# A change to a kernel

A Trainium2 kernel in Tile. Each change is traced through the code before it is run; then its result is given, and at the end why.

## The inputs

From the reference program:

~~~python
D_MODEL = 1024
BATCH = 1
SEQ = 1024
DEPTH = 1
DEC_BATCH = 8
DEC_SEQ = 1
PAST_LEN = 8192
PAGE_SIZE = 128
LRU_WIDTH = D_MODEL
LRU_BLOCKS = 16
LRU_BLOCK = LRU_WIDTH // LRU_BLOCKS
CONV_W = 4
LRU_C = 8.0
N_HEADS = 16
N_KV = 4
HEAD_DIM = D_MODEL // N_HEADS
GROUP = N_HEADS // N_KV
WINDOW = 128
Q_W = N_HEADS * HEAD_DIM
KV_W = N_KV * HEAD_DIM
N_MEM = 256
N_XHEADS = 4
XHEAD_DIM = D_MODEL // N_XHEADS
XW = N_XHEADS * XHEAD_DIM
N_BRANCH = 3
D_FF = -(-8 * D_MODEL // (3 * 256)) * 256
LN_EPS = 1e-5
ALPHA = (2 * DEPTH) ** 0.25
BETA = (8 * DEPTH) ** -0.25
COL_WIDTHS = (LRU_WIDTH, LRU_WIDTH, Q_W, KV_W, KV_W, XW, N_BRANCH * D_MODEL)
SPLIT_IDX = [int(c) for c in np.cumsum(COL_WIDTHS)[:-1]]
IN_COLS = int(sum(COL_WIDTHS))
kernel_name = "hybrid_rglru_swa_memxattn_decode_step"
_drawn_inputs = setup_inputs
def setup_inputs(seed: int = 0) -> dict:
    key = jax.random.key(seed)
    ks = iter(jax.random.split(key, 40))
    nrm = lambda shape, s=1.0: jax.random.normal(next(ks), shape, jnp.float32) * s
    L = DEPTH
    a_init = jax.random.uniform(next(ks), (L, LRU_WIDTH), jnp.float32, 0.9, 0.999)
    return {
        "x_prompt": nrm((BATCH, SEQ, D_MODEL)),
        "x_sample": nrm((DEC_BATCH, DEC_SEQ, D_MODEL)),
        "state_conv": nrm((L, DEC_BATCH, CONV_W - 1, LRU_WIDTH)),
        "state_h": nrm((L, DEC_BATCH, LRU_WIDTH)),
        "cache_win_k": nrm((L, DEC_BATCH, WINDOW, N_KV, HEAD_DIM)),
        "cache_win_v": nrm((L, DEC_BATCH, WINDOW, N_KV, HEAD_DIM)),
        "cache_mem_k": nrm((L, DEC_BATCH, N_MEM, N_XHEADS, XHEAD_DIM)),
        "cache_mem_v": nrm((L, DEC_BATCH, N_MEM, N_XHEADS, XHEAD_DIM)),
        "mem_prompt": nrm((BATCH, N_MEM, D_MODEL)),
        "w_mem_kv": nrm((L, D_MODEL, 2 * XW), D_MODEL ** -0.5),
        "w_in": nrm((L, D_MODEL, IN_COLS), D_MODEL ** -0.5),
        "b_gates": nrm((L, N_BRANCH, D_MODEL), 0.02),
        "conv_w": nrm((L, CONV_W, LRU_WIDTH), CONV_W ** -0.5),
        "conv_b": nrm((L, LRU_WIDTH), 0.02),
        "lru_wa": nrm((L, LRU_BLOCKS, LRU_BLOCK, LRU_BLOCK), LRU_BLOCK ** -0.5),
        "lru_ba": nrm((L, LRU_WIDTH), 0.02),
        "lru_wx": nrm((L, LRU_BLOCKS, LRU_BLOCK, LRU_BLOCK), LRU_BLOCK ** -0.5),
        "lru_bx": nrm((L, LRU_WIDTH), 0.02),
        "lru_lambda": jnp.log(a_init) - jnp.log1p(-a_init),
        "sinks": nrm((L, N_HEADS), 0.5),
        "w_branch": nrm((L, N_BRANCH, D_MODEL, D_MODEL), D_MODEL ** -0.5),
        "w_out": nrm((L, D_MODEL, D_MODEL), BETA * D_MODEL ** -0.5),
        "ln1_g": 1.0 + nrm((L, D_MODEL), 0.02),
        "ln1_b": nrm((L, D_MODEL), 0.02),
        "w_gate_up": nrm((L, D_MODEL, 2 * D_FF), D_MODEL ** -0.5),
        "w_down": nrm((L, D_FF, D_MODEL), BETA * D_FF ** -0.5),
        "ln2_g": 1.0 + nrm((L, D_MODEL), 0.02),
        "ln2_b": nrm((L, D_MODEL), 0.02),
    }
def setup_inputs(seed=0):
    import zlib
    import numpy as np
    out = dict(_drawn_inputs(seed))
    spreads = {}
    factors = {'b_gates': 37.608,
     'lru_ba': 8.0,
     'lru_bx': 7.369,
     'sinks': 30.685,
     'ln1_g': 2.716,
     'ln1_b': 2.797,
     'ln2_g': 7.88,
     'ln2_b': 8.752}
    for name, (base, spread) in spreads.items():
        noise = np.random.default_rng([zlib.crc32(name.encode()), seed]).standard_normal(out[name].shape)
        drawn = base * np.exp(spread * noise) if base else spread * noise
        out[name] = __import__('jax').numpy.asarray(drawn.astype(out[name].dtype))
    for name, factor in factors.items():
        out[name] = (out[name] * factor).astype(out[name].dtype)
    return out
~~~

## The kernel

This version passes the check below. Parts that the changes do not touch are left out, as marked.

~~~python
import math
from collections import deque
from contextlib import ExitStack
from functools import partial
from itertools import accumulate, chain
import concourse.bass as bass
import concourse.tile as tile
from concourse import mybir
F32 = mybir.dt.float32
F32R = mybir.dt.float32r
AF = mybir.ActivationFunctionType
ALU = mybir.AluOpType
# ... lines 13 to 29 left out
NA = 384
# ... lines 31 to 67 left out
V_BG, V_CW, V_CB, V_BA, V_BX, V_LAM = 0, 24, 56, 64, 72, 80
V_G1, V_B1, V_G2, V_B2, V_SNK, V_SNKD, V_EPS, V_N = 88, 96, 104, 112, 120, 136, 137, 138
class Builder:
# ... lines 71 to 73 left out
        self.io = io
# ... lines 75 to 88 left out
    def split_scaled(self, hi, lo, src, scale):
        nc = self.nc
        nc.scalar.mul(hi, src, scale)
        nc.vector.scalar_tensor_tensor(lo, src, scale, hi.bitcast(F32), op0=ALU.mult, op1=ALU.subtract)
# ... lines 93 to 122 left out
    def branch_rows(self, br, c):
        act = self.act.setdefault(br, [[None] * 3 for _ in range(KT)])
        t0, n = CH[c]
        for k in range(KT):
# ... lines 127 to 130 left out
            queue = self.nc.gpsimd if br != "c" and c < 2 else self.nc.sync
            queue.dma_start(lo.bitcast(F32), self.scr[br][:, k, t0:t0 + n])
# ... lines 133 to 152 left out
    def setup(self):
        nc, ctx, tc, io = self.nc, self.ctx, self.tc, self.io
        self.cst = ctx.enter_context(tc.tile_pool(name="cst", bufs=1))
# ... lines 156 to 159 left out
        self.vec = self.cst.tile([P, V_N], F32, name="vec")
        nc.vector.memset(self.ones.bitcast(F32), 1.0 / D)
        self.shift = self.cst.tile([P, P], F32R, name="shift")
        nc.vector.memset(self.shift.bitcast(F32), -1.0 / 256)
        idle = self.bank("o", "idle")[:, :P]
        for _ in range(WARM):
            nc.tensor.matmul(idle, self.ones, self.ones, start=True, stop=True)
    def load_consts(self):
        nc, io = self.nc, self.io
        nc.sync.dma_start(self.ident, io["cst"][:, 0:P])
    def zt(self, name):
        return self.z.tile([P, T], F32, tag="z", name=name, bufs=9)
    def opening(self):
        nc, io, tc = self.nc, self.io, self.tc
        for j in range(4 * len(T_ROOMS)):
            self.tp.tile([P, 4, QS], F32R, tag=f"t{j}", name=f"troom{j}", bufs=1)
        self.ts = [[None] * 7, [None] * 7]
        self.xraw, self.xt, x = {}, {}, {}
        w = {}
        def weight(u, m):
            src = io["win"][36 + 2 * u + m]
            held = u and self.t_room(4, m, f"w{u}{m}")
            for e in range(2):
                n = 512 - (u + m + e == 0) * 384
                raw = self.half_raw(src[:, e * 512:e * 512 + n], n, f"wo{u}{m}{e}")
                if u:
                    hi, lo = (a.rearrange("p k n -> p (k n)")[:, e * 512:(e + 1) * 512] for a in held)
                else:
                    hi, lo = self.half_pair(f"wo{u}{m}{e}_")
                self.split(hi[:, :n], lo[:, :n], raw[:, :n])
                if n < 512:
                    yield
                    nc.sync.dma_start(raw[:, n:], src[:, n:512])
                    self.split(hi[:, n:], lo[:, n:], raw[:, n:])
                yield [(hi[:, i:i + P], lo[:, i:i + P]) for i in range(0, 512, P)]
        def piece(q, kh, parts=(4,)):
            th, p = q // 2, q % 2
            raw = self.zt(f"x{kh}{q}")
            src = io["xQ"][kh, q]
            i = {(0, 0): 0, (1, 0): 3, (1, 1): 5}.get((kh, th))
            hi, lo = self.t_room(6 if i is None else i, p, f"t{kh}{q}")
            self.xraw[kh, th, p] = raw
            x[kh, q] = hi, lo
            if i is not None:
                self.ts[p][i] = hi, lo
            for n, k in zip(parts, accumulate(parts, initial=0)):
                cut = slice(k * QN, (k + n) * QN)
                self.x_loaded = nc.sync.dma_start(raw[:, cut], src[:, cut]).ins
                self.split(hi[:, k:k + n, :QN], lo[:, k:k + n, :QN], raw[:, cut].rearrange("p (k n) -> p k n", n=QN))
                yield
        def bank(q, u, m):
            return self.bank(("mm", "s", "t")[(2 * u + m) % 3], f"uo{u}{m}_{q}")[:, :QN]
        def rows(q, kh):
            return [tuple(a[:, k, :QN] for a in x[kh, q]) for k in range(4)]
        def gated(q, u, m, ps):
            t = self.w1.tile([P, QN], F32, tag=("p1s", "p5s")[m], name=f"uot{u}{m}_{q}", bufs=2)
            g = 2 * u + m
            nc.scalar.activation(t, ps, AF.Tanh, bias=self.hbg[:, g:g + 1], scale=0.5)
            nc.sync.dma_start(self.scr["g"][:, g, q * QN:(q + 1) * QN], t)
        def products(q, u):
            for m in range(2):
                ps = bank(q, u, m)
                self.mm3(ps, list(zip(w[u, m], rows(q, 0) + rows(q, 1))))
                gated(q, u, m, ps)
        def half(ps, kh, ws):
            for k, ((sh, sl), (xh, xl)) in enumerate(zip(ws, rows(0, kh))):
                mm = partial(nc.tensor.matmul, ps, skip_group_check=kh > 0)
                mm(sh, xh, start=kh + k == 0, stop=False)
                mm(sh, xl, start=False, stop=False)
                mm(sl, xh, start=False, stop=k == 3)
        tiles = [(u, m) for u in OPENING for m in range(2)]
        self.hbg = self.cst.tile([P, 24], F32, name="hbg")
        made = {t: weight(*t) for t in tiles}
        ps, firsts = {}, {}
        for kh in range(2):
            for n, t in enumerate(tiles):
                xs = piece(0, kh, (1, 1, 2) if kh == 0 else (2, 2)) if n == 0 else ()
                if n + kh == 0:
                    next(made[t])
                    next(xs)
                ws = next(made[t])
# ... lines 241 to 249 stand in the diff
                    gated(0, *t, ps[t])
                else:
                    firsts[t] = ws
        for q in PIECES[1:]:
            for kh in range(2):
                list(piece(q, kh))
        with tc.issue_after(self.x_loaded):
            self.load_consts()
            self.load_lru()
        for u in OPENING:
            products(PIECES[1], u)
        for p in range(2):
            self.x_sums(p)
            for u in OPENING:
                products(PIECES[2 + p], u)
    def t_room(self, i, p, name):
        at = 4 * T_ROOMS.index(i) + 2 * p
        return [self.tp.tile([P, 4, QS], F32R, tag=f"t{at + e}", name=f"{name}{x}", bufs=1) for e, x in enumerate("hl")]
    def x_keep(self, i, p, src, sign=1.0):
        hi, lo = self.t_room(i, p, f"ts{i}{p}")
        self.ts[p][i] = hi, lo
        src = src.rearrange("p (k n) -> p k n", k=4)
        split = self.split if sign > 0 else partial(self.split_scaled, scale=sign)
        split(hi[:, :, :QN], lo[:, :, :QN], src)
    def x_sums(self, p):
        nc = self.nc
        x = lambda kh, th: self.xraw[kh, th, p]
        def both(name, a, b, op=ALU.subtract):
            self.xt[name, p] = self.zt(f"{name}_{p}")
            nc.vector.tensor_tensor(self.xt[name, p], a, b, op)
            return self.xt[name, p]
        self.x_keep(1, p, both("t1", x(0, 0), x(0, 1)))
        t3 = both("t3", x(1, 1), x(0, 1))
        t2 = both("t2", t3, x(0, 0), ALU.add)
        self.x_keep(2, p, t2, -1.0)
        both("t4", t2, x(1, 0))
    def fast_load(self, u, src0, src1):
        h = D // 2
        st = {"raw": [[None, None], [None, None]], "u": u}
        def load(*halves):
            for j, e in halves:
                src = (src0, src1)[j]
                st["raw"][j][e] = self.half_raw(src[:, e * h:(e + 1) * h], h, f"ur{u}_{j}{e}")
        st["load"] = load
        return st
    def fast_quarter(self, st, i):
        nc, ((a11, a12), (a21, a22)), u = self.nc, st["raw"], st["u"]
        if i in (1, 2, 4, 5):
            src = self.ws.tile([P, D // 2], F32, tag="sum", name=f"us{u}_{i}", bufs=self.sums)
            a, b = {1: (a21, a22), 2: (st.get(1), a11), 4: (a11, a21), 5: (st.get(2), a12)}[i]
            nc.vector.tensor_add(src, a, b)
            st[i] = src
        else:
            src = {0: a11, 3: a12, 6: a22}[i]
        hi, lo = self.half_pair(f"u{u}_{i}")
        self.split(hi, lo, src)
        st["q", i] = hi, lo
    def fast_product(self, st, i, p, ts, ps, opens):
        nc = self.nc
        sh, sl = st["q", i]
        th, tl = ts[p][i]
        mm = partial(nc.tensor.matmul, ps, skip_group_check=not opens)
        for k in range(4):
            w, xh, xl = slice(k * P, (k + 1) * P), th[:, k, :QN], tl[:, k, :QN]
            mm(sh[:, w], xh, start=opens and k == 0, stop=False)
            mm(sh[:, w], xl, start=False, stop=False)
            self.last_mm = mm(sl[:, w], xh, start=False, stop=k == 3).ins
    def fast_step(self, st, i, ts, finish):
        nc, u = self.nc, st["u"]
        cols = lambda th, p: slice(HT * th + QN * p, HT * th + QN * (p + 1))
        small = lambda tag, p: self.w1.tile([P, QN], F32, tag=tag, name=f"{tag}{u}_{p}", bufs=2)
        if i == 3:
            st["za"] = self.zt(f"za{u}")
        if i == 4:
            st["zb"] = self.zt(f"zb{u}")
        for p in range(2):
            if i == 0:
                st["b", p] = self.bank("mm", f"ub{u}_{p}")[:, :QN]
            elif i == 1:
                st["d", p] = self.bank("t", f"ud{u}_{p}")[:, :QN]
            elif i == 3:
# ... lines 331 to 337 left out
            elif i == 3:
                self.last_vec = nc.vector.tensor_add(st["za"][:, cols(0, p)], c, st["s", 0, p]).ins
            elif i == 4:
                self.last_vec = nc.vector.scalar_tensor_tensor(st["zb"][:, cols(1, p)], b, -1.0, st["s", 1, p],
                                                               op0=ALU.mult, op1=ALU.subtract).ins
            elif i == 5:
# ... lines 344 to 357 left out
        nc, io, tc = self.nc, self.io, self.tc
# ... lines 359 to 399 left out
    def spill(self, z, m, name, scale):
# ... lines 401 to 403 left out
        nc.scalar.mul(hp.bitcast(F32R), zp, scale)
        nc.vector.scalar_tensor_tensor(zp.bitcast(F32R), zp, scale, hp, op0=ALU.mult, op1=ALU.subtract)
# ... lines 406 to 408 left out
        nc, io = self.nc, self.io
# ... lines 410 to 429 left out
        nc, io = self.nc, self.io
# ... lines 431 to 438 left out
        nc, io = self.nc, self.io
# ... lines 440 to 479 left out
    def mem_scores(self, h, half, q, mk):
        nc = self.nc
        out = []
        for pr in range(2):
# ... lines 484 to 493 left out
            for u in range(2):
                nc.scalar.activation(p[:, u * 256:(u + 1) * 256], s[:, u * 256:(u + 1) * 256], AF.Exp,
                                     bias=st[:, u:u + 1], scale=1.0, accum_out=st[:, 2 + u:3 + u])
# ... lines 497 to 566 left out
    def win_scores(self, kv, ops, b):
# ... lines 568 to 578 left out
        for pr in range(2):
# ... lines 580 to 585 left out
            for u in range(2):
                g = 2 * pr + u
                nc.vector.tensor_tensor_reduce(pg[g], s[:, u * 256:u * 256 + n], msk, 1.0, snk[:, g:g + 1],
                                               ALU.add, ALU.min, st[:, g:g + 1])
        for g in range(4):
            x = p[:, g, :n + 1]
            nc.scalar.activation(x, x, AF.Exp, bias=st[:, g:g + 1], scale=-1.0, accum_out=st[:, 4 + g:5 + g])
# ... lines 593 to 612 left out
    def win_values(self, kv, vs, b, pp):
# ... lines 614 to 623 left out
        for i in range(2):
            dst = self.scr["s"][:, 2 * kv + i, b * P:(b + 1) * P].rearrange("(e d) t -> d e t", e=2)
            nc.sync.dma_start(dst, ob[:, i * 256:(i + 1) * 256].rearrange("p (e t) -> p e t", e=2))
# ... lines 627 to 646 left out
    def product(self, step, br, m, c, wb, gate):
# ... lines 648 to 651 left out
        dst = self.M[m][:, t0:t0 + n]
        if step == 0:
            nc.vector.scalar_tensor_tensor(dst, t, 1.0, ps, op0=ALU.add, op1=ALU.mult)
            return
        self.last_vec = nc.vector.scalar_tensor_tensor(t, t, 1.0, ps, op0=ALU.add, op1=ALU.mult).ins
        nc.vector.tensor_add(dst, dst, t)
        if step == 2:
            hi, lo = self.hl(m, t0, n)
            self.split(hi, lo, dst)
            self.merged[m][c] = (hi, lo)
    def branch(self, step, br):
# ... lines 663 to 666 left out
        for m, c in order:
            if br == "a" and m == 0 and c:
                self.load_branch(br, c)
            elif (br, m, c) in ROWS_AT:
# ... lines 671 to 681 left out
    def lru_consts(self):
        nc = self.nc
        lam = self.vec[:, V_LAM:V_LAM + KT]
# ... lines 685 to 689 left out
        nc.vector.tensor_scalar_mul(self.nsnk, self.vec[:, V_SNK:V_SNK + 16], -1.0)
        nc.vector.tensor_scalar_mul(self.hba, self.vec[:, V_BA:V_BA + 8], 0.5)
        nc.vector.tensor_scalar_mul(self.hbx, self.vec[:, V_BX:V_BX + 8], 0.5)
        nc.vector.scalar_tensor_tensor(t, lam, -1.0, lam, op0=ALU.mult, op1=ALU.max)
        nc.scalar.activation(e, t, AF.Exp, scale=-1.0)
# ... lines 695 to 703 left out
        nc.vector.tensor_scalar(t, lam, -1.0, 0.0, op0=ALU.mult, op1=ALU.max)
        nc.vector.scalar_tensor_tensor(t, acc, 2.0, t, op0=ALU.mult, op1=ALU.add)
# ... lines 706 to 719 left out
        nc, io = self.nc, self.io
# ... lines 721 to 724 left out
    def lru(self, m, xr, yr):
        nc, io, vec = self.nc, self.io, self.vec
        col = lambda base: vec[:, base + m:base + m + 1]
# ... lines 728 to 732 left out
        nc.scalar.activation(xc, xr, AF.Identity, bias=col(V_CB), scale=cw[3])
        buf = self.scv[:, m, :, :]
        for i in (2, 1, 0):
            d = 3 - i
            stt(xc[:, d:TP], xr[:, :TP - d], cw[i], xc[:, d:TP], op0=ALU.mult, op1=ALU.add)
            stt(xc[:, TP:T], buf[:, i, :], cw[i], xc[:, TP:T], op0=ALU.mult, op1=ALU.add)
# ... lines 739 to 745 left out
        for c, (t0, n) in enumerate(THIRDS):
# ... lines 747 to 749 left out
            for j, (dst, hb) in enumerate(((a, self.hba), (ti, self.hbx))):
                ps = self.bank("o", f"g{m}_{j}_{c}")[:, :n]
                self.mm3(ps, [((wgh[:, j * P:(j + 1) * P], wgl[:, j * P:(j + 1) * P]), (xch, xcl))])
                nc.scalar.activation(dst[:, t0:t0 + n], ps, AF.Tanh, bias=hb[:, m:m + 1], scale=0.5)
                yield
        sp2, sp4n = self.sp2[:, m:m + 1], self.sp4n[:, m:m + 1]
        stt(ti, ti, 1.0, xc, op0=ALU.add, op1=ALU.mult)
        th = self.zt(f"th{m}")
        nc.scalar.activation(th, a, AF.Tanh, bias=sp2, scale=sp2)
        yield
        nc.scalar.activation(a, a, AF.Exp, bias=sp4n, scale=sp4n)
# ... lines 761 to 763 left out
        stt(th, a, 1.0, th, op0=ALU.add, op1=ALU.mult)
        yield
        stt(sq, a, 1.0, sq, op0=ALU.add, op1=ALU.mult)
        nc.gpsimd.tensor_scalar(a, th, -1.0, 1.0, op0=ALU.mult, op1=ALU.add)
        yield
        stt(ti, ti, 0.5, sq, op0=ALU.mult, op1=ALU.mult)
        yield
        nc.vector.tensor_tensor_scan(sq[:, :TP], a[:, :TP], ti[:, :TP], 0.0, op0=ALU.mult, op1=ALU.add)
# ... lines 772 to 777 left out
        nc.scalar.activation(g, yr, AF.Square, scale=GELU_A)
        yield
        stt(g, g, 1.0, yr, op0=ALU.add, op1=ALU.mult)
        nc.scalar.activation(g, g, AF.Tanh, scale=GELU_C)
        yield
        stt(g, g, 1.0, yr, op0=ALU.add, op1=ALU.mult)
        yield
        stt(g, sq, 0.5, g, op0=ALU.mult, op1=ALU.mult)
# ... lines 786 to 794 left out
    def dec_mem(self, h):
        nc, io, ph = self.nc, self.io, self.dp
# ... lines 797 to 817 left out
        for b in range(NB):
# ... lines 819 to 821 left out
            for kt in range(2):
                junk = ph.tile([P, 256], F32, tag="dj", name=f"dcj{b}_{h}_{kt}", bufs=1)
                nc.vector.scalar_tensor_tensor(junk, kk[:, kt * 256:(kt + 1) * 256], 1.0,
                                               qb[:, (b % 2) * 256:(b % 2 + 1) * 256], op0=ALU.mult, op1=ALU.mult,
# ... lines 826 to 834 left out
        nc.scalar.activation(pr, ps[:NB, :256], AF.Exp, bias=st[:NB, 0:1], scale=1.0, accum_out=st[:NB, 1:2])
# ... lines 836 to 843 left out
        for b in range(NB):
# ... lines 845 to 847 left out
            for f in range(2):
                junk = ph.tile([P, 256], F32, tag="dj", name=f"dcw{b}_{h}_{f}", bufs=1)
                nc.vector.scalar_tensor_tensor(junk, vv[:, f * 256:(f + 1) * 256], 1.0,
                                               pb[:, (b % 2) * 256:(b % 2 + 1) * 256], op0=ALU.mult, op1=ALU.mult,
# ... lines 852 to 854 left out
    def dec_heads(self, dst, src, to):
        nc = self.nc
        half = lambda r: slice(r * 64, r * 64 + 64)
        for e in range(2):
            for r in range(2):
                for j in range(2):
                    m = 4 * j + 2 * e
                    if to:
                        nc.vector.tensor_copy(dst[half(e), :, j, e, r::2].rearrange("p b i -> p i b"),
                                              src[half(r), m:m + 2, :])
                    else:
                        nc.scalar.copy(dst[half(r), m:m + 2, :], src[half(e), :, j, e, r::2].rearrange("p b i -> p i b"))
    def dec_load(self, what):
        nc, io, kd = self.nc, self.io, self.kd.rearrange("p (m b) -> p m b", b=NB)
# ... lines 869 to 880 left out
        nc, io, dp = self.nc, self.io, self.dp
# ... lines 882 to 901 left out
    def dec_win_softmax(self):
        nc, dp = self.nc, self.dp
        ps = self.bank("mm", "dst")
# ... lines 905 to 907 left out
        snk = self.vec[:, V_SNKD:V_SNKD + 1]
# ... lines 909 to 911 left out
        nc.scalar.activation(pr, ps[:, :P], AF.Exp, bias=st[:, 0:1], scale=1.0, accum_out=st[:, 1:2])
        nc.scalar.activation(st[:, 2:3], snk, AF.Exp, bias=st[:, 0:1], scale=1.0)
# ... lines 914 to 920 left out
        nc, io, dp = self.nc, self.io, self.dp
# ... lines 922 to 960 left out
    def layer_norm(self, c, r, s1, gcol, emit, name, late=False, bank="o"):
# ... lines 962 to 969 left out
            nc.scalar.activation(sq, r[m], AF.Square)
            if m:
                nc.vector.tensor_add(s2, s2, sq)
            if m % 4 == 3:
                yield
        var = self.col_mean(s2, n, f"{name}va{c}", bank)
        rs = ph.tile([P, CW], F32, tag="s2", name=f"{name}rs{c}", bufs=1)[:, :n]
        nc.scalar.activation(rs, var, AF.Sqrt, bias=self.vec[:, V_EPS:V_EPS + 1])
        if late:
            yield
        nc.vector.reciprocal(rs, rs)
        for m in range(KT):
            nc.vector.scalar_tensor_tensor(r[m], r[m], self.vec[:, gcol + m:gcol + m + 1], rs, op0=ALU.mult,
                                           op1=ALU.mult)
            emit(m, r[m])
            if m == 3:
                yield
    def norm_step(self):
        if self.norm is not None:
            with self.tc.issue_after(self.last_mm):
                next(self.norm, None)
    def norm_start(self, norm):
        self.norm = norm
        next(norm)
    def last_layer_norm(self, n, r, product, gcol, emit, view):
        nc, ph = self.nc, self.ph
        ones = self.ones.bitcast(F32)
        tile_ = lambda tag, name, bufs: view(ph.tile([P, n], F32, tag=tag, name=name, bufs=bufs))
        s1, s2 = tile_("s1", "ls1", 1), tile_("s2", "ls2", 1)
        hi, lo = (view(ph.tile([P, n], F32R, tag=f"c0{e}", name=f"c0{e}", bufs=1)) for e in "hl")
        e1, e2 = (view(self.bank("t", x)[:, :n]) for x in ("le1", "le2"))
        def account(m):
            sq = s2 if m == 0 else tile_("sq", f"lsq{m}", 2)
            nc.scalar.activation(sq, r[m], AF.Square)
            if m == 7:
                return sq
            if m == 1:
                nc.vector.tensor_add(s1, r[0], r[1])
            elif m:
                nc.vector.tensor_add(s1, s1, r[m])
            if m:
                nc.gpsimd.tensor_add(s2, s2, sq)
        for m in range(KT):
            ps = view(product(m, m < LATE))
            if m in LAST_AT:
                with self.behind_weights():
                    self.norm_step()
            if m >= LATE:
                nc.tensor.matmul(ps, self.shift, hi, start=False, stop=False)
                nc.tensor.matmul(ps, self.shift, lo, start=False, stop=True)
            nc.vector.scalar_tensor_tensor(r[m], r[m], ALPHA, ps, op0=ALU.mult, op1=ALU.add)
            if m == 1:
                s = tile_("xres", "lc0", 2)
                nc.vector.tensor_add(s, r[0], r[1])
                self.split(hi, lo, s)
            elif m == LATE - 1:
                with self.tc.issue_after(self.last_mm):
                    c0 = view(self.bank("o", "c0")[:, :n])
                    nc.tensor.matmul(c0, self.shift, hi, start=True, stop=False)
                    nc.tensor.matmul(c0, self.shift, lo, start=False, stop=True)
                for k in range(LATE):
                    nc.vector.tensor_add(r[k], c0, r[k])
                    account(k)
            elif m >= LATE:
                sq = account(m)
        nc.tensor.matmul(e1, ones, s1, start=True, stop=False)
        nc.tensor.matmul(e2, ones, s2, start=True, stop=False)
        nc.tensor.matmul(e1, ones, r[7], start=False, stop=True)
        nc.tensor.matmul(e2, ones, sq, start=False, stop=True)
        mu, rs = tile_("xres", "lmu", 2), tile_("gt", "lrs", 1)
        nc.scalar.activation(rs, e1, AF.Square)
        nc.scalar.copy(mu, e1)
        nc.vector.tensor_sub(rs, e2, rs)
        nc.scalar.activation(rs, rs, AF.Sqrt, bias=self.vec[:, V_EPS:V_EPS + 1])
        for m in (0, 3, 4, 5, 6, 7, 2):
            (nc.gpsimd if m else nc.vector).tensor_sub(r[m], r[m], mu)
        last = nc.vector.reciprocal(rs, rs).ins
        self.norm_step()
        for m in (0, 3, 4, 5, 6, 1, 7, 2):
            with self.tc.issue_after(last):
                if m == 1:
                    nc.vector.tensor_sub(r[m], r[m], mu)
                last = nc.vector.tensor_mul(r[m], r[m], rs).ins
            emit(m, r[m], self.vec[:, gcol + m:gcol + m + 1])
    def out_proj(self, merged):
        nc, io, ph = self.nc, self.io, self.ph
        self.accs = [self.acc.tile([P, T], F32, tag="acc", name=f"acc{m}", bufs=8) for m in range(KT)]
        self.norm = None
        w = [None] * KT
        for c, (t0, n) in enumerate(CH):
            s1 = ph.tile([P, CW], F32, tag="s1", name=f"o1s{c}", bufs=1)[:, :n]
            rs = []
            for m in range(KT):
                if c == 0:
                    w[m] = self.resident(io["wout"][m], KT, f"wo{m}", 0)
                ps = self.mm_res(w[m], merged, c, f"op{m}_{c}", tag=("mm", "s")[m % 2])
                if m in NORM_AT:
                    self.norm_step()
                xr = ph.tile([P, CW], F32, tag="xres", name=f"xres{m}_{c}", bufs=2)[:, :n]
                nc.sync.dma_start(xr, io["xT"][:, m, t0:t0 + n])
                nc.scalar.mul(xr, xr, ALPHA)
                r = self.accs[m][:, t0:t0 + n]
                self.last_vec = nc.vector.scalar_tensor_tensor(r, ps, 0.5, xr, op0=ALU.mult, op1=ALU.add).ins
                if m == 1:
                    nc.vector.tensor_add(s1, rs[0], r)
                elif m > 1:
                    nc.vector.tensor_add(s1, s1, r)
                rs.append(r)
                self.sum_turn(6, 4)
            def emit(m, v, t0=t0, n=n):
                hi, lo = self.hl(m, t0, n)
                nc.scalar.activation(v, v, AF.Identity, bias=self.vec[:, V_B1 + m:V_B1 + m + 1])
                self.split(hi, lo, v)
            self.norm_start(self.layer_norm(c, rs, s1, V_G1, emit, "n1"))
    def direct_units(self):
        nc, io = self.nc, self.io
        def held(src, n, name):
            out = []
            for e in range(2):
                raw = self.half_raw(src[:, e * 512:(e + 1) * 512], 512, f"{name}r{e}_")
                hi, lo = (self.tp.tile([P, HT], F32R, tag="t", name=f"{name}{x}{e}_", bufs=32)[:, :512] for x in "hl")
                self.split(hi, lo, raw)
                out += [(hi[:, i:i + P], lo[:, i:i + P]) for i in range(0, 512, P)]
            return out
        def piece(f, q, wg, wu):
            t0, n = DIRECT_AT[q]
            act = [self.hl(k, t0, n) for k in range(KT)]
            pg, pu = (self.bank(tag, f"f{x}{f}_{q}")[:, :n] for tag, x in ((("s", "t")[q % 2], "g"), ("mm", "u")))
            self.mm3(pg, list(zip(wg, act)))
            for _ in range(2):
                self.norm_step()
            t = self.w1.tile([P, 264], F32, tag="gt", name=f"ft{f}_{q}", bufs=2)[:, :n]
            nc.scalar.activation(t, pg, AF.Tanh, scale=0.5)
            nc.vector.scalar_tensor_tensor(t, t, 1.0, pg, op0=ALU.add, op1=ALU.mult)
            self.mm3(pu, list(zip(wu, act)))
            nc.vector.scalar_tensor_tensor(t, pu, 0.5, t, op0=ALU.mult, op1=ALU.mult)
            nc.sync.dma_start(self.scf[f][:, t0:t0 + n], t)
        w = {}
        for f in DIRECT:
            make = self.weights if f == 0 else held
            w[f] = [make(io["wgu"][x + f], D, f"wf{x}_{f}") for x in (0, NF)]
        self.ht = [[None] * 4 for _ in range(7)]
        for n, m, q in ((0, 0, 0), (3, 4, 0), (5, 4, 1)):
            self.ht[n] = [[self.hl(m + k, (q + 2 * p) * QN, QN) for p in range(2)] for k in range(4)]
        for q in range(4):
            for f in DIRECT:
                piece(f, q, *w[f])
            yield
    def h_sums(self, i):
        nc = self.nc
        def room(i, k):
            return tuple(self.tp.tile([P, HT], F32R, tag="t", name=f"h{i}_{k}{x}", bufs=32) for x in "hl")
        def pair(i, k, src, sign=1.0, own=None):
            hi, lo = own or room(i, k)
            self.ht[i][k] = [(hi[:, o:o + QN], lo[:, o:o + QN]) for o in (0, QN)]
            (self.split if sign > 0 else partial(self.split_scaled, scale=sign))(hi, lo, src)
        wide = lambda name, k: self.cb.tile([P, HT], F32, tag="w", name=f"{name}{k}", bufs=6)
        two = lambda a: a.rearrange("p (q n) -> p q n", q=2)
        x = lambda kh, th, k: self.accs[4 * kh + k].rearrange("p (q h n) -> p q h n", q=2, h=2)[:, :, th, :]
        if i == 2:
            self.t2 = [None] * 4
            own = [[room(i, k) for k in range(4)] for i in (2, 4)]
        for k in range(4):
            if i == 1:
                t1 = wide("t1", k)
                nc.vector.tensor_sub(two(t1), x(0, 0, k), x(0, 1, k))
                pair(1, k, t1)
            elif i == 2:
# ... lines 1138 to 1147 left out
    def unit_step(self, st, i):
        nc, f = self.nc, st["u"]
        small = lambda tag, p: self.w2.tile([P, QN], F32, tag=tag, name=f"{tag}{f}_{p}", bufs=2)
        for p in range(2):
            if i == 0:
                st["b", p] = self.bank("mm", f"fb{f}_{p}")[:, :QN]
            elif i == 1:
                st["d", p] = self.bank("t", f"fd{f}_{p}")[:, :QN]
            elif i == 3:
# ... lines 1157 to 1178 left out
            elif i == 3:
                self.last_vec = nc.vector.tensor_add(za[:, lo_], c, st["s", 0, p]).ins
            elif i == 4:
                st["zb", p] = small("zb", p)
                self.last_vec = nc.vector.scalar_tensor_tensor(st["zb", p], b, -0.5, st["s", 1, p],
                                                               op0=ALU.mult, op1=ALU.subtract).ins
            elif self.held is None:
# ... lines 1186 to 1188 left out
    def unit_end(self, st, i, p, f, za, t, b, d):
        nc, lo_, hi_ = self.nc, slice(0, QN), slice(QN, HT)
        if i == 5:
            nc.vector.tensor_add(za[:, hi_], d, st["s", 2, p])
            nc.scalar.activation(t, za, AF.Tanh, scale=0.5)
            nc.vector.scalar_tensor_tensor(t, t, 1.0, za, op0=ALU.add, op1=ALU.mult)
            nc.vector.tensor_mul(t[:, hi_], t[:, hi_], st["zb", p])
        else:
            self.last_vec = nc.vector.scalar_tensor_tensor(t[:, lo_], b, -0.5, t[:, lo_], op0=ALU.mult, op1=ALU.mult).ins
# ... lines 1198 to 1200 left out
    def sum_turn(self, period, at):
# ... lines 1202 to 1204 left out
        elif n == at and self.sum_job:
# ... lines 1206 to 1228 left out
    def row_sums(self, k, x00, x01, x10, x11, t1, t4, queue):
# ... lines 1230 to 1232 left out
        nc.vector.scalar_tensor_tensor(x00, x01, -1.0, x00, op0=ALU.mult, op1=ALU.subtract)
        nc.vector.scalar_tensor_tensor(t4, x00, -1.0, x10, op0=ALU.mult, op1=ALU.subtract)
        for i, a in ((1, t1), (4, x01), (2, x00), (6, t4)):
            queue.dma_start(self.scs[k][:, ROW_AT[i] * NA:(ROW_AT[i] + 1) * NA], a)
# ... lines 1237 to 1244 left out
        io, st = self.io, {}
# ... lines 1246 to 1283 left out
        yield
    def row_pair(self, side, k, name, src, n):
        hi, lo = (self.gd.tile([P, NA], F32R, tag=f"{side}{2 * k + e}", name=f"g{x}{name}", bufs=1)[:, :n]
                  for e, x in enumerate("hl"))
        dst = lo.bitcast(F32)
        self.nc.gpsimd.dma_start(dst.rearrange("p (q n) -> p q n", q=2) if n != NA else dst, src)
        self.row_cast = self.split(hi, lo, dst)
        return hi, lo
    def down_row(self, i, k, side):
        if i in ROW_AT:
            src = self.scs[k][:, ROW_AT[i] * NA:(ROW_AT[i] + 1) * NA]
        else:
            f, o = {0: (k, 0), 3: (k + KD, 0), 5: (k + KD, HT)}[i]
            src = self.scf[f][:, o:o + NA]
        return self.row_pair(side, k, f"{i}_{k}", src, NA)
    def last_row(self, f):
        src = self.scf[f].rearrange("p (q n) -> p q n", q=2)[:, :, NA:]
        return self.row_pair("ba"[f // KD], f % KD, f"c_{f}", src, 2 * NC)
    def kept(self, i, j, e):
        return self.gd.tile([P, DOWN_PIECES[e][1] * P], F32R, tag=f"k{i}{j}{e}", name=f"wk{i}_{j}_{e}", bufs=1)
    def down_weights(self, i, j, e):
        k0, nk = DOWN_PIECES[e]
        o, n = k0 * P, nk * P
        if i in SUM_AT:
            src = self.scw[j][:, SUM_AT[i], o:o + n]
        else:
            o += (i > 0) * KD * P
            src = self.io["wdn"][2 * j + (i == 6)][:, o:o + n]
        raw = self.half_raw(src, n, f"wd{i}_{j}_{e}r")
        if i in KEPT:
            hi = self.wpool.tile([P, D // 2], F32R, tag="qh", name=f"wd{i}_{j}_{e}h", bufs=5)
            lo = self.lows[i, j, e] = self.kept(i, j, e)
        else:
            hi, lo = self.half_pair(f"wd{i}_{j}_{e}")
        self.cast_w, self.sub_w = self.split(hi[:, :n], lo[:, :n], raw[:, :n]), self.last_sub
        return hi, lo
    def weights_of(self, kind, *at):
        if kind == "l":
            return self.last_weights(*at)
        return self.first_weights.get(at) or self.down_weights(*at)
    def behind_weights(self):
        held = ExitStack()
        held.enter_context(self.tc.issue_after(self.cast_w))
        held.enter_context(self.tc.issue_after(self.sub_w))
        return held
    def last_weights(self, m, kh, e):
        k0, nk = DOWN_PIECES[e]
        o, n = (kh * KD + k0) * P, nk * P
        raw = self.half_raw(self.io["wdn"][m][:, o:o + n], n, f"wl{m}_{kh}_{e}r")
        i = (0, 3, None, 6)[2 * (m % 2) + kh]
        if i is None:
            hi, lo = self.half_pair(f"wl{m}_{kh}_{e}")
            self.cast_w, self.sub_w = self.split(hi[:, :n], lo[:, :n], raw[:, :n]), self.last_sub
        else:
            hi, lo = self.wpool.tile([P, D // 2], F32R, tag="qh", name=f"wl{m}_{kh}_{e}h", bufs=5), self.lows[i, m // 2, e]
            self.cast_w = self.nc.scalar.copy(hi[:, :n], raw[:, :n]).ins
        return hi, lo
    def rooms(self):
        side = lambda x, ks: [(f"{x}{2 * k + e}", NA) for k in ks for e in range(2)]
        low = lambda i, js: [(f"k{i}{j}{e}", DOWN_PIECES[e][1] * P) for j in js for e in range(3)]
        for tag, n in (low(6, range(4)) + low(3, (0,)) + low(0, range(4)) + side("a", range(8, KD)) + low(3, (1, 2, 3))
                       + side("b", range(KD)) + [("pad", 64)] + side("a", range(8))):
            self.gd.tile([P, n], F32R, tag=tag, name=f"room_{tag}", bufs=1)
    def down_begin(self):
        self.norm, self.lows = None, {}
        self.rooms()
        first = partial(self.down_row, DOWN_ORDER[0])
        self.first_rows = [first(k, "a") for k in range(8)]
        self.first_weights = {(DOWN_ORDER[0], 0, e): self.down_weights(DOWN_ORDER[0], 0, e) for e in range(3)}
        with self.tc.issue_after(self.row_cast):
            self.first_weights.update({(DOWN_ORDER[0], 1, e): self.down_weights(DOWN_ORDER[0], 1, e) for e in range(3)})
            for held in self.held:
                held()
        self.first_rows += [first(k, "a") for k in range(8, KD)]
    def down(self):
        nc, io, ph = self.nc, self.io, self.ph
        at = (0, HT)
        r = [[a[:, o:o + NA] for a in self.accs] for o in at]
        act = self.first_rows
        banks = {}
        s1 = [ph.tile([P, CW], F32, tag=f"s1{x}", name=f"o2s{x}", bufs=1)[:, :NA] for x in range(2)]
        done = [[], []]
        def emit_to(dst):
            def emit(m, v, scale=1.0):
                nc.scalar.activation(v, v, AF.Identity, bias=self.vec[:, V_B2 + m:V_B2 + m + 1], scale=scale)
                nc.sync.dma_start(dst(m), v)
            return emit
        def evict(i, j, ps):
            side, m = {0: (0, 0), 3: (0, 0), 2: (1, 0), 5: (1, 0), 1: (1, 1), 4: (1, 1), 6: (0, 1)}[i]
            m += 2 * j
            dst = r[side][m]
            if i in (0, 2):
                nc.vector.scalar_tensor_tensor(dst, dst, ALPHA, ps, op0=ALU.mult, op1=ALU.add)
            elif i in (1, 6):
                nc.vector.scalar_tensor_tensor(dst, dst, ALPHA, ps, op0=ALU.mult, op1=ALU.subtract)
            elif i == 4:
                nc.vector.tensor_sub(dst, dst, ps)
            else:
                nc.vector.tensor_add(dst, dst, ps)
            if i in (3, 4, 5, 6):
                done[side].append(dst)
                if len(done[side]) == 2:
                    nc.vector.tensor_add(s1[side], *done[side])
                elif len(done[side]) > 2:
                    nc.vector.tensor_add(s1[side], s1[side], dst)
        def norm_of(side):
            emit = emit_to(lambda m: io["o_y"][:, m, at[side]:at[side] + NA])
            self.norm_start(self.layer_norm(side, r[side], s1[side], V_G2, emit, "n2", True, "t"))
        halves = [(m, 0) for m in range(EARLY)] + [(m, kh) for m in range(KT) for kh in range(m < EARLY, 2)]
        pieces = [("d", i, j) for i in DOWN_ORDER for j in range(KT // 2)] + [("l", *h) for h in halves]
        pieces = deque((*p, e) for p in pieces for e in range(len(DOWN_PIECES)))
        ready = deque()
        def fetch():
            if pieces:
                ready.append(self.weights_of(*pieces.popleft()))
            return ready
        for _ in range(2):
            fetch()
        last = [None] * NF
        for n, i in enumerate(DOWN_ORDER):
            ahead = deque(range(KD))
            nxt = [None] * KD
            for j in range(KT // 2):
                opens = i in (0, 1, 3)
                if opens:
                    tag = ("mm", "o", "mm", "mm")[j] if i == 0 else "st"[j % 2]
                    banks["b" if i == 0 else "c", j] = self.bank(tag, f"dl{i}_{j}")[:, :NA]
                ps = banks["b" if i in (0, 2, 4, 6) else "c", j]
                mm = partial(nc.tensor.matmul, ps, skip_group_check=not opens)
                for e, (k0, nk) in enumerate(DOWN_PIECES):
                    wh, wl = fetch().popleft()
                    for k in range(k0, k0 + nk):
                        w = slice((k - k0) * P, (k - k0 + 1) * P)
                        xh, xl = act[k]
                        mm(wh[:, w], xh, start=opens and k == 0, stop=False)
                        mm(wh[:, w], xl, start=False, stop=False)
                        self.last_mm = mm(wl[:, w], xh, start=False, stop=k == KD - 1).ins
                    with self.behind_weights():
                        if ahead:
                            k = ahead.popleft()
                            if i == 6:
                                last[k] = self.last_row(k)
                            else:
                                nxt[k] = self.down_row(DOWN_ORDER[n + 1], k, "ba"[n % 2])
                        if i == 6 and (j, e) in ((1, 2), (2, 2)):
                            self.norm_step()
                evict(i, j, ps)
            act = nxt
            if i == 0:
                self.last_sums()
            if i == 4:
                norm_of(1)
        later = deque(range(KD, NF))
        open_ = {}
        def half(m, kh, ps, closes):
            for e, (k0, nk) in enumerate(DOWN_PIECES):
                wh, wl = fetch().popleft()
                if later:
                    f = later.popleft()
                    with self.behind_weights():
                        last[f] = self.last_row(f)
                for k in range(k0, k0 + nk):
                    w = slice((k - k0) * P, (k - k0 + 1) * P)
                    xh, xl = last[kh * KD + k]
                    nc.tensor.matmul(ps, wh[:, w], xh, start=kh + k == 0, stop=False)
                    nc.tensor.matmul(ps, wh[:, w], xl, start=False, stop=False)
                    self.last_mm = nc.tensor.matmul(ps, wl[:, w], xh, start=False,
                                                    stop=closes and kh == 1 and k == KD - 1).ins
        for m in range(EARLY):
# ... lines 1453 to 1468 left out
        nc, tc, io = self.nc, self.tc, self.io
# ... lines 1470 to 1561 left out
class Finish:
# ... lines 1563 to 1567 left out
    def late(self, dst, ps):
        if self.b.held is not None:
            self.b.held.append(partial(self.late_now, dst, ps))
        else:
            self.late_now(dst, ps)
# ... lines 1573 to 1577 left out
    def late_now(self, dst, ps):
        nc, b = self.b.nc, self.b
        if self.kind == "gate":
            m = 2 * self.j + 1
            b.last_late = nc.scalar.activation(dst, ps, AF.Tanh, bias=b.hbg[:, m:m + 1], scale=-0.5).ins
        else:
            b.last_late = nc.scalar.mul(dst, ps, -1.0).ins
# ... lines 1585 to 1587 left out
    def done_steps(self, za, zb):
        nc, b, io, j = self.b.nc, self.b, self.b.io, self.j
        if self.kind == "gate":
            for z, m in ((za, 2 * j), (zb[:, HT:], 2 * j + 1)):
                nc.scalar.activation(z, z, AF.Tanh, bias=b.hbg[:, m:m + 1], scale=0.5)
            for e, z in enumerate((za, zb)):
                nc.sync.dma_start(b.scr["g"][:, 2 * j + e, :], z)
        elif self.kind == "lru":
            b.side[0].append(b.lru(j, za, zb))
        elif self.kind == "v":
            b.side[0].append(b.v_rows((za, zb)))
        else:
            scale = {"xq": 1.0 / 16.0, "q": 0.125, "k": 1.0}[self.kind]
            sign = -1.0 if self.kind == "q" else 1.0
            dec = {"xq": b.qdc, "q": b.qds, "k": b.kd}[self.kind]
            for e, z in enumerate((za, zb)):
                m = 2 * j + e
                nc.scalar.mul(dec[:, m * NB:(m + 1) * NB], z[:, TP:T], scale)
                if self.kind == "k":
                    nc.sync.dma_start(io["o_pwk"][:, m, :], z[:, TP - P:TP])
                b.spill(z, m, self.kind, sign * scale)
            if self.kind == "xq":
                b.side[1].append(b.dec_mem(j))
_INS = {
    "xT": (P, KT, T), "xQ": (2, 4, P, 4 * QN), "memT": (P, KT * NM), "wmk": (KT, P, D), "wmv": (8, P, D), "win": (60, P, D),
    "wbr": (24, P, D), "wout": (KT, P, D), "wgu": (2 * NF, P, D), "wdn": (KT, P, NF * P), "wlru": (KT, P, 256),
    "vec": (P, V_N), "cst": (P, P + 256), "scv": (P, KT, 3, NB), "sh": (P, KT, NB), "cwk": (NB, P, 256),
# ... lines 1615 to 1621 left out
def _pack(i):
# ... lines 1623 to 1652 left out
    o["vec"] = np.concatenate(
# ... lines 1654 to 1681 left out
def _program():
    import concourse.bacc as bacc
    nc = bacc.Bacc("TRN2", target_bir_lowering=False, num_devices=1, dynamic_dma_scratch_size=1024)
    io = {n: nc.dram_tensor(n, s, F32, kind="ExternalInput").ap() for n, s in _INS.items()}
    io.update({n: nc.dram_tensor(n, s, F32, kind="ExternalOutput").ap() for n, s in _OUTS.items()})
# ... lines 1687 to 1695 left out
~~~

## The check

Each version is built for the chip and then run in the instruction-level simulator with its race detector on. The run must end, and the outputs must be finite and agree with the reference within bounds. A version can fail by a data race, a semaphore race, a deadlock, NaN or inf, wrong values, a read of memory that it has not written, or a refusal by the build. The simulator fills memory that was never written with NaN and refuses most reads of bytes that still belong to an earlier tile. Tile gives a tile its slot at its first write; tiles of one tag take their slots in the order in which the code first writes them, while other ready work may be reordered; a deadlock over slots is found when the kernel is built. The race detector takes semaphore waits and drains, with what follows from them, as order. Queue order serves between TensorE's matmuls and transposes, except in the row-tile case below; on another engine it does not order a compute instruction's write after an earlier compute instruction's read, whatever the distance. It also counts as data races, when nothing orders them, two engines on one PSUM bank and 32-partition quadrant, reads included; two matmuls from different row tiles of one tiling mode into one bank and quadrant; and two Pool instructions in which different Q7 cores both read or both write the same 16 partitions, the cores being counted from each operand's start partition. A wait on an engine's compute instruction covers its earlier compute instructions. Most reads of SBUF or PSUM bytes last written under another tensor's name are refused, padding included.

## Change 1, to the kernel above

~~~diff
--- before.py
+++ after.py
@@ -241,9 +241,9 @@
                 list(xs)
                 if kh == 0:
                     ps[t] = bank(0, *t)
-                    if n == 3:
-                        nc.sync.dma_start(self.vec, io["vec"])
-                        nc.vector.tensor_scalar_mul(self.hbg, self.vec[:, V_BG:V_BG + 24], 0.5)
+                elif n == 1:
+                    nc.sync.dma_start(self.vec, io["vec"])
+                    nc.vector.tensor_scalar_mul(self.hbg, self.vec[:, V_BG:V_BG + 24], 0.5)
                 half(ps[t], kh, ws)
                 if kh:
                     w[t] = firsts[t] + ws
~~~

### Trace

1. The diff has one hunk, in the `kh` / `n` loop of `opening`.
   - Removed: under `if kh == 0:`, the nested `if n == 3:` holding `nc.sync.dma_start(self.vec, io["vec"])` and the `tensor_scalar_mul` into `self.hbg`.
   - Added: the same two instructions under `elif n == 1:`, which pairs with `if kh == 0:` and so runs only for `kh == 1`.
   - Touched: the SBUF tiles `self.vec` ([128, 138] fp32) and `self.hbg` ([128, 24] fp32), both in the `cst` pool. No PSUM bank, tag, shape or index changes.

2. When does the moved pair run? `for kh in range(2)` encloses `for n, t in enumerate(tiles)`. Before the change the pair ran at (kh, n) = (0, 3). After it, the pair runs at (1, 1), once. It still runs, since `tiles` holds two entries per `u` in `OPENING`, so n = 1 exists. It is traced after the whole kh = 0 pass and after the (1, 0) trip.

3. Who reads `self.hbg` first? `gated` contains `nc.scalar.activation(t, ps, AF.Tanh, bias=self.hbg[:, g:g + 1], scale=0.5)`. In the loop its call stands behind `half(ps[t], kh, ws)`: under `if kh:` come `w[t] = firsts[t] + ws` and `gated(0, *t, ps[t])`, and the `else` branch holds `firsts[t] = ws`. So the kh = 0 trips do not call it, and every kh = 1 trip does.

4. The loop by hand, new version.
   - (0, 0): `ps[t]` is taken, `half` opens the group with `start=True` at k = 0, and `firsts[t]` is stored. `hbg` is not touched.
   - (0, 1), (0, 2), (0, 3): the same, with no load of `vec`.
   - (1, 0): `xs` is `piece(0, 1, (2, 2))`, drained by `list(xs)`. `kh == 0` is false and `n == 1` is false, so neither arm runs. `half` adds k = 0..3 with `skip_group_check=True`. Then `gated(0, u, 0, ps)` reads column `g = 2 * u + 0` of `hbg`.
   - (1, 1): now the `dma_start` into `vec` and the multiply into `hbg` are traced, then `half`, then `gated`, which reads column `2 * u + 1`.
   - The last trip of kh = 1: `half` and `gated`, with `hbg` written.

5. Could anything else have written `hbg` before (1, 0)? It is created just above the loop as `self.hbg = self.cst.tile([P, 24], F32, name="hbg")`. Between there and (1, 0) come the `weight` generators (raw loads and splits), `piece` (x loads and splits), `bank` and `half`. None of the printed ones names `hbg`. `setup` fills `ones` and `shift`, neither of which is this tile. The only printed writer is the moved `tensor_scalar_mul`.

6. Could Tile place that later write ahead of the (1, 0) read? Dependencies follow the traced order, so this write, traced after a read of bytes that it covers, is a write-after-read and must wait for it. The activation at (1, 0) therefore has no producer for its bias and cannot receive the halved gate biases. The tile's slot also comes only at its first write, which is traced later. The read thus meets bytes that no instruction has written under the name `hbg`.

7. Is `vec` read too early as well? The multiply at (1, 1) reads `self.vec[:, V_BG:V_BG + 24]`, columns 0 to 23, straight after the DMA that fills it, so that edge is an ordinary read-after-write with Tile's wait. `load_consts` and `load_lru` follow the loop. `products` calls `gated` after the loop too, with `hbg` written by then. These places close.

8. Do the moved instructions add an engine or bank conflict? The multiply works SBUF to SBUF on VectorE in quadrant 0 with one tensor input and an immediate. The DMA is a plain load on the sync queue. No operand is illegal, and the PSUM banks held by `ps` are unaffected.

9. Weighing: one fault, met on every schedule, is the `bias=self.hbg[:, g:g + 1]` read of trip (1, 0), one trip before the first write of `hbg`. Were the read let through, unwritten bytes hold NaN and the tanh would carry it into `scr["g"]`, but the unwritten read itself comes first. A complaint at build about a tile with no slot is the less likely form. The forecast is a read of memory that was never written.

Verdict before the run: it reads memory that it has not written, or goes out of bounds (chance of passing: 3 in 100).

### Result

The version read memory that it had not written, or went out of bounds.

~~~text
RuntimeError: Attempt to read data for sbuf tensor hbg_190 (id: 21) accessed memory that's uninitialized
~~~

## Trying a fix

Step 6 found this fault: the message's `hbg_190` is the tile `self.hbg`, read as bias at (kh, n) = (1, 0), one trip before `elif n == 1:` admits its only printed write. The repair must admit that write at (1, 0) or earlier, ahead of `gated`.

~~~diff
--- before.py
+++ after.py
@@ -242,5 +242,5 @@
                 if kh == 0:
                     ps[t] = bank(0, *t)
-                elif n == 1:
+                elif n == 0:
                     nc.sync.dma_start(self.vec, io["vec"])
                     nc.vector.tensor_scalar_mul(self.hbg, self.vec[:, V_BG:V_BG + 24], 0.5)
~~~

With `elif n == 0:` the load of `vec` and the multiply into `hbg` are traced once, at (1, 0), after `list(xs)` and before `half` and `gated`. Every bias read then follows the write and waits for it. The pair stays in the second pass, as the change intended. No tile, slot or bank is added; the remaining risk is a left-out earlier reader of `vec` or an effect on the schedule, and both look small. Chance of passing: 95 in 100.

The patched version passed the check.

The run confirms that tracing the load and multiply at (1, 0) gives the bias reads a written `hbg`; the patched version was not run on a chip. The patch cures the fault and adds no wait beyond that read's own. It gives up one trip of the change's delay: (1, 0) instead of (1, 1).

## Why change 1 failed

The deciding rule is the checker's, as the message shows it for this read: for most reads, an activation's bias among them, SBUF bytes must be written before they are read. Before the change, the load and multiply at (0, 3) stood ahead of every kh = 1 trip and so protected the same `gated` lines.

A chip would be harmed too (not run): by the code, the first gate tile of piece 0 would take leftover SBUF bytes as its bias.

The trace in hindsight. The forecast was right. Step 4 decided it; step 3 supplied the reader, and step 6 showed that no dependency could bring the write forward. Step 5 rested on printed lines only: the bodies of `half_raw`, `split` and `bank` are left out, and the message confirms that none of them had written the bytes read. Step 9 kept open a complaint at build about a tile with no slot; the result settles it, since the error came as a read of uninitialized SBUF data. Its ranking of the unwritten read ahead of a NaN in `scr["g"]` held as well. The passing run of the patched version agrees with these steps.

To carry over. When a constant's load and preparation move to a later trip of a loop, find the first trip whose code reads the constant and confirm that the write is traced before that read.
